# A change to a kernel

A Trainium2 kernel in raw Bass. Each change is traced through the code before it is run; then its result is given, and at the end why.

## The inputs

From the reference program:

~~~python
D_MODEL = 1024
BATCH = 1
SEQ = 512
DEPTH = 1
DEC_BATCH = 1
DEC_SEQ = 256
PAST_LEN = 128
SSM_EXPAND = 2
D_INNER = SSM_EXPAND * D_MODEL
SSM_HEAD_DIM = 64
SSM_HEADS = D_INNER // SSM_HEAD_DIM
SSM_GROUPS = 8
HEADS_PER_GROUP = SSM_HEADS // SSM_GROUPS
D_STATE = 128
CONV_K = 5
CHUNK = 128
CONV_CH = D_INNER + 2 * SSM_GROUPS * D_STATE
DT_MIN = 1e-3
DT_MAX = 1e-1
POOL_WIDTH = D_MODEL
POOL_WINDOWS = (2, 4, 8, 16)
POOL_GROUPS = len(POOL_WINDOWS)
POOL_GROUP_DIM = POOL_WIDTH // POOL_GROUPS
N_EXPERTS = 16
CAPACITY_FACTOR = 2
EXPERT_FF = 2816
EPS = 1e-6
IN_COLS = D_INNER + CONV_CH + 2 * SSM_HEADS + POOL_WIDTH + 2 * D_MODEL
kernel_name = "hybrid_ssd_pool_ec_encoder"
~~~

The reference program's inputs, by name, type and shape:

~~~text
x_prompt: float32 [1, 512, 1024]
x_sample: float32 [1, 256, 1024]
norm_mix_w: float32 [1, 1024]
w_in: float32 [1, 1024, 9280]
conv_w: float32 [1, 5, 4096]
conv_b: float32 [1, 4096]
dt_bias_f: float32 [1, 32]
dt_bias_b: float32 [1, 32]
a_log_f: float32 [1, 32]
a_log_b: float32 [1, 32]
d_skip: float32 [1, 32]
ssm_norm_w: float32 [1, 2048]
w_ssm_out: float32 [1, 2048, 1024]
w_pool: float32 [1, 4, 256, 256]
pool_scale: float32 [1, 1024]
w_o: float32 [1, 1024, 1024]
norm_ffn_w: float32 [1, 1024]
w_router: float32 [1, 1024, 16]
w_gate: float32 [1, 16, 1024, 2816]
w_up: float32 [1, 16, 1024, 2816]
w_down: float32 [1, 16, 2816, 1024]
norm_final_w: float32 [1024]
~~~

## The kernel

This version passes the check below. Parts that the changes do not touch are left out, as marked.

~~~python
from contextlib import ExitStack
import concourse.bass as bass
from concourse import mybir
F32 = mybir.dt.float32
F32R = mybir.dt.float32r
I32 = mybir.dt.int32
ALU = mybir.AluOpType
ACT = mybir.ActivationFunctionType
AX_X = mybir.AxisListType.X
SP, Pool, Activation, PE, DVE = (mybir.EngineType.SP, mybir.EngineType.Pool, mybir.EngineType.Activation,
                                 mybir.EngineType.PE, mybir.EngineType.DVE)
P = 128
D = 1024
KD = D // P
SEQS = (512, 256)
T = sum(SEQS)
NT = T // P
NTP = SEQS[0] // P
# ... lines 19 to 28 left out
WINDOWS = (2, 4, 8, 16)
PB = 8
POOL_IN = PB + SEQS[0] + 2 * PB + SEQS[1] + PB
E = 16
CAPS = tuple(2 * s // E for s in SEQS)
SLOTS = sum(CAPS)
FT = 2816 // P
UNITS = (2,) * 5 + (1,) + (2,) * 5 + (1,)
NU = len(UNITS)
RAW = 3
UT = max(UNITS)
TURN_AT = 5
UW = UT * P * (2 * KD + KD)
# ... lines 42 to 58 left out
    return nc.Fori(first, end, engines=[engine], hint_back_edge=True)
# ... lines 60 to 66 left out
class Alloc:
# ... lines 68 to 71 left out
    def sb(self, name, shape, dt=F32):
        return self.ctx.enter_context(self.nc.sbuf_tensor(name, shape, dt))
    def ps(self, name, shape):
        return self.ctx.enter_context(self.nc.psum_tensor(name, shape, F32))
# ... lines 76 to 80 left out
    def sems(self, *names):
        return [self.sem(n) for n in names]
def prepare(nc, A, cst, h_hi, h_lo, head_tab, acs):
    with ExitStack() as ctx:
# ... lines 85 to 108 left out
        m_x = a.sems(*[f"m_x{c}" for c in range(NT)])
        m_xT, m_small, m_const, m_acs = a.sems("m_xT", "m_small", "m_const", "m_acs")
        s_ssq, s_rstd, s_diag, s_bc, s_hT = a.sems("s_ssq", "s_rstd", "s_diag", "s_bc", "s_hT")
        s_dt, s_dve, s_act, s_cum, s_cumT, s_copy = a.sems("s_dt", "s_dve", "s_act", "s_cum", "s_cumT", "s_copy")
        s_hh = a.sem("s_hh")
        s_neg, s_absv, s_ones, s_dA, s_de = a.sems("s_neg", "s_absv", "s_ones", "s_dA", "s_de")
# ... lines 115 to 122 left out
        def _(sp):
# ... lines 124 to 133 left out
        def _(pool):
# ... lines 135 to 142 left out
        def _(act):
# ... lines 144 to 156 left out
            for k in range(KD):
                act.wait_ge(s_hT, k + 1)
                act.activation(h_hi[:, k, :], hT[:, k, :], ACT.Copy).then_inc(s_hh, 1)
            act.wait_ge(s_absv, 1)
            act.activation(e[:], e[:], ACT.Exp).then_inc(s_act, 1)
            for d, src in enumerate((p_bc, p_T)):
                act.wait_ge(s_cumT, d + 1)
                act.activation(acT[:, d].rearrange("r c l -> r (c l)"), src[0:G * H, 0:T], ACT.Copy).then_inc(s_copy, 1)
# ... lines 165 to 169 left out
        def _(pe):
# ... lines 171 to 193 left out
        def _(dve):
# ... lines 195 to 243 left out
def mixer(nc, A, cst, h_hi, h_lo, head_tab, acs, ys):
    with ExitStack() as ctx:
# ... lines 246 to 252 left out
        raw = a.sb("w_raw", [P, 2, KD * P])
# ... lines 254 to 282 left out
        m_par, s_ysp, s_wh, s_wl = a.sems("m_par", "s_ysp", "s_wh", "s_wl")
        s_raw = a.sems("s_raw0", "s_raw1")
        s_bc = a.sems(*[f"s_bc{i}" for i in range(DEC)])
        s_zero, s_go, s_hpar, s_cpar = a.sems("s_zero", "s_go", "s_hpar", "s_cpar")
        s_proj, s_pad, s_tap, s_conv, s_tanh, s_u = a.sems("s_proj", "s_pad", "s_tap", "s_conv", "s_tanh", "s_u")
        s_zt, s_zs = a.sems("s_zt", "s_zs")
        s_tr, s_xb, s_cbm, s_ct, s_xdt = a.sems("s_tr", "s_xb", "s_cbm", "s_ct", "s_xdt")
        s_ust, s_stm, s_st = a.sems("s_ust", "s_stm", "s_st")
        s_seg, s_exp, s_m, s_y = a.sems("s_seg", "s_exp", "s_m", "s_y")
        s_ycs, s_yc, s_yz = a.sems("s_ycs", "s_yc", "s_yz")
        s_sq, s_rs, s_yn, s_yt, s_yte = a.sems("s_sq", "s_rs", "s_yn", "s_yt", "s_yte")
        def is0(g):
            return isinstance(g, int) and g == 0
        def unit(g, m, half):
            return ((wx_hi, wx_lo) if m < 4 else (wz_hi, wz_lo))[half][:, m % 2, :]
        block = ctx.enter_context(nc.Block())
        @block.sync
        def _(sp):
            sp.dma_start(conv_tab[:], A["conv_tab"]).then_inc(m_par, 16)
            sp.dma_start(skip_tab[:], A["d_skip"]).then_inc(m_par, 16)
            def load(g, m):
                if not (is0(g) and m < 2):
                    sp.wait_ge(s_wl, 6 * g + (m - 1))
                src = A["w_x"][bass.ds(g, 1), m].rearrange("g p n -> p (g n)")
                sp.dma_start(raw[:, m % 2], src).then_inc(s_raw[m % 2], 16)
# ... lines 308 to 313 left out
        def _(pool):
            def load_bc(gs, c):
                if not (is0(gs) and c < DEC):
                    pool.wait_ge(s_y, 6 * gs + (c - DEC + 1))
                pool.dma_start(dec[:, c % DEC].rearrange("p d h l -> p (d h) l"),
                               acs[bass.ds(gs * 2 * H, 2 * H), c * P:(c + 1) * P].partition_broadcast(P))\
                    .then_inc(s_bc[c % DEC], 16)
            def ssd(gs):
# ... lines 322 to 327 left out
                for lo, hi in ((0, NTP), (NTP, NT)):
                    col = chunk_col(lo)
                    ins = pool.tensor_copy(ct[:, lo:hi, :].rearrange("p c n -> p (c n)"),
                                           u[:, 3, col:col + (hi - lo) * P])
# ... lines 332 to 357 left out
        def _(act):
            def high(g, m):
                act.wait_ge(s_raw[m % 2], 48 * g + 16 * (m // 2 + 1))
                if not is0(g) or m in (2, 3):
                    act.wait_ge(s_proj, 6 * g + (m - 3 if m < 2 else m - 1 if m < 4 else 0))
                act.activation(unit(g, m, 0), raw[:, m % 2], ACT.Copy).then_inc(s_wh, 1)
            def to_pad(g, j):
# ... lines 365 to 367 left out
                act.activation(pad[:, j % 2, 2:2 + SEQS[0]], pp[j % 2][:, 0:SEQS[0]], ACT.Copy)
                act.activation(pad[:, j % 2, 6 + SEQS[0]:6 + T], pp[j % 2][:, SEQS[0]:T], ACT.Copy)\
# ... lines 370 to 375 left out
            def tanh_z(g, j):
                lo, hi = (0, NTP) if j == 4 else (NTP, NT)
                act.wait_ge(s_proj, 6 * g + (j + 1))
                if not is0(g):
                    act.wait_ge(s_yz, 6 * g + (hi - NT))
                act.activation(zs[:, lo:hi, :].rearrange("p c w -> p (c w)"), pp[j % 2][:, 0:(hi - lo) * GW],
                               ACT.Tanh, scale=0.5).then_inc(s_zt, 1)
            def rows(gs, c):
# ... lines 384 to 387 left out
                act.activation(xtok[:, c, :], ptr[:, 0:2, :].rearrange("p a b -> p (a b)"), ACT.Copy)
                act.activation(btok[:, c, :], ptr[:, 2, :], ACT.Copy).then_inc(s_xb, 1)
# ... lines 390 to 407 left out
            def y_out(gy, c):
# ... lines 409 to 411 left out
                act.activation(yt[:, :, c * P:(c + 1) * P], pyt.rearrange("p (i n) -> p i n", i=2), ACT.Copy)\
                   .then_inc(s_yte, 1)
                if c == NT - 1:
                    act.wait_ge(s_yte, 6 * gy + NT)
                    act.dma_start(ys[bass.ds(gy, 1)].rearrange("o p i t -> p (o i) t"), yt[:]).then_inc(s_ysp, 16)
# ... lines 417 to 480 left out
        def _(pe):
            def project(g, n):
                j, part = divmod(n, 3) if n < 12 else ((4, n - 12) if n < 16 else (5, n - 16))
                last = part == (2, 2, 2, 2, 3, 1)[j]
                if part == 0:
# ... lines 486 to 489 left out
                    pe.wait_ge(s_wl, 6 * g + min(j + 1, 5) + (j >= 4))
# ... lines 491 to 581 left out
        def _(dve):
            def low(g, m):
                dve.wait_ge(s_wh, 6 * g + (m + 1))
                dve.tensor_tensor(unit(g, m, 1), raw[:, m % 2], unit(g, m, 0).bitcast(F32), ALU.subtract)\
                   .then_inc(s_wl, 1)
# ... lines 587 to 607 left out
            def gate(g, j):
                lo, hi = (0, NTP) if j == 4 else (NTP, NT)
                dve.wait_ge(s_zt, 2 * g + (j - 3))
                flat = zs[:, lo:hi, :].rearrange("p c w -> p (c w)")
                dve.scalar_tensor_tensor(out=flat, in0=flat, scalar=1.0, in1=pp[j % 2][:, 0:(hi - lo) * GW],
                                         op0=ALU.add, op1=ALU.mult).then_inc(s_zs, 1)
            def conv_params(g):
                if not is0(g):
                    dve.wait_ge(s_conv, 4 * g)
                dve.tensor_scalar(conv_par[:].unsqueeze(1), conv_tab[:, bass.ds(g, 1), :], 0.5, None, ALU.mult)\
                   .then_inc(s_cpar, 1)
                dve.wait_ge(s_cpar, g + 1)
            def head_params(gs):
# ... lines 621 to 623 left out
                dve.tensor_copy(skip[:].unsqueeze(1), skip_tab[:, bass.ds(gs, 1), :])
                dve.tensor_copy(head_par[:].rearrange("p k c x -> p (k c x)").unsqueeze(1),
                                head_tab[:].rearrange("p g k c x -> p g (k c x)")[:, bass.ds(gs, 1), :])\
# ... lines 627 to 655 left out
            N_YCS = sum(2 + (c in FWD_STATE) + (c in BWD_STATE) - 1 for c in range(NT))
# ... lines 657 to 746 left out
def ssm_out(nc, A, ys, ya):
    with ExitStack() as ctx:
# ... lines 749 to 751 left out
        raw = a.sb("ws_raw", [P, 2, KD * P])
# ... lines 753 to 755 left out
        m_nw, s_yh, s_yl, s_wh, s_wl, s_use, s_ev = a.sems(
            "o_nw", "o_yh", "o_yl", "o_wh", "o_wl", "o_use", "o_ev")
        s_y = a.sems("o_y0", "o_y1")
        s_raw = a.sems("o_raw0", "o_raw1")
        block = ctx.enter_context(nc.Block())
        @block.gpsimd
        def _(pool):
# ... lines 763 to 767 left out
        def _(sp):
            sp.dma_start(nw[:], A["ssm_norm"]).then_inc(m_nw, 16)
            with loop(nc, SP, 0, KD) as i:
                for half in range(2):
                    sp.wait_ge(s_wl, 2 * i + (half + 1))
                    src = A["w_s"][bass.ds(2 * i + half, 1)].rearrange("u p n -> p (u n)")
                    sp.dma_start(raw[:, half], src).then_inc(s_raw[half], 16)
        @block.scalar
        def _(act):
            def high(i):
                for half in range(2):
                    act.wait_ge(s_raw[half], 16 * i + 16)
                    act.wait_ge(s_use, 2 * i + (half + 1))
                    act.activation(w_hi[:, half], raw[:, half], ACT.Copy).then_inc(s_wh, 1)
            def tile(i, s, last=False):
# ... lines 783 to 785 left out
                act.activation(ya[:, bass.ds(i, 1), :].rearrange("p o t -> p (o t)"), po[s][:, 0:T], ACT.Copy)\
# ... lines 787 to 790 left out
            for g in range(G):
                act.wait_ge(s_y[g % 2], 16 * (g // 2 + 1))
                for i in range(2):
                    act.activation(y_hi[:, 2 * g + i, :], y_raw[:, g % 2, i, :], ACT.Copy,
# ... lines 795 to 801 left out
        def _(dve):
            def low(i):
                for half in range(2):
                    dve.wait_ge(s_wh, 2 * i + (half + 1))
                    dve.tensor_tensor(w_lo[:, half], raw[:, half], w_hi[:, half].bitcast(F32), ALU.subtract)\
                       .then_inc(s_wl, 1)
            dve.sem_inc(s_wl, 2)
# ... lines 809 to 819 left out
        def _(pe):
            pe.sem_inc(s_use, 2)
            with loop(nc, PE, 0, KD // 2) as it:
                for s in range(2):
                    i = 2 * it + s
                    pe.wait_ge(s_ev, i + 1)
                    for half in range(2):
                        pe.wait_ge(s_wl, 2 * i + (half + 3))
                        for k in range(KD):
                            kk = half * KD + k
                            pe.wait_ge(s_yl, kk + 1)
                            for n0, n1 in ((0, SEQS[0]), (SEQS[0], T)):
                                for j, (w, y) in enumerate(three(w_hi, w_lo, y_hi, y_lo)):
                                    mm = pe.matmul(po[s][:, n0:n1], w[:, half, k * P:(k + 1) * P], y[:, kk, n0:n1],
                                                   start=(kk == 0 and j == 0), stop=(kk == 2 * KD - 1 and j == 2))
                        mm.then_inc(s_use, 1)
def gates(nc, A, h_hi, h_lo, ya, m_hi, m_lo):
    with ExitStack() as ctx:
        a = Alloc(nc, ctx)
        raw = a.sb("wg_raw", [P, 2, KD * P])
# ... lines 840 to 849 left out
        m_ps, m_ic = a.sems("q_ps", "q_ic")
        s_raw = a.sems("q_raw0", "q_raw1")
        s_wh, s_wl, s_mm, s_ev, s_zero, s_win, s_cnt, s_pool, s_ph, s_pl = a.sems(
            "q_wh", "q_wl", "q_mm", "q_ev", "q_zero", "q_win", "q_cnt", "q_pool", "q_ph", "q_pl")
        s_half, s_ga, s_gb, s_m, s_mh, s_ml = a.sems("q_half", "q_ga", "q_gb", "q_m", "q_mh", "q_ml")
# ... lines 855 to 857 left out
        MAP = 5
# ... lines 859 to 866 left out
        def _(sp):
            sp.dma_start(pscale[:], A["pool_scale"]).then_inc(m_ps, 16)
            for m in range(TOTAL):
                q, j = divmod(m, NUN)
                if m >= 2:
                    sp.wait_ge(s_wl, m - 1)
                src = A["w_p"][q] if j == MAP else A["w_g"][q, j if j < MAP else j - 1]
                sp.dma_start(raw[:, m % 2, 0:width(m)], src).then_inc(s_raw[m % 2], 16)
# ... lines 875 to 879 left out
        def _(pe):
# ... lines 881 to 892 left out
            for q in range(NQ):
                for kind, i in ORDER:
                    pe.wait_ge(s_wl, m + 1)
# ... lines 896 to 905 left out
        def _(act):
            def high(m):
                if m >= TOTAL:
                    return
                act.wait_ge(s_raw[m % 2], 16 * (m // 2 + 1))
                if m >= 2:
                    act.wait_ge(s_mm, products(m - 2))
                act.activation(w_hi[:, m % 2, 0:width(m)], raw[:, m % 2, 0:width(m)], ACT.Copy).then_inc(s_wh, 1)
            def take(q, kind, i):
                n = 8 * q + ORDER.index((kind, i))
                act.wait_ge(s_mm, n + 1)
                src = pq[n % 4]
                if kind == U:
                    act.activation(up[:, i, PB:PB + SEQS[0]], src[:, 0:SEQS[0]], ACT.Copy)
                    ins = act.activation(up[:, i, 3 * PB + SEQS[0]:3 * PB + T], src[:, SEQS[0]:T], ACT.Copy)
                elif kind == MX:
                    ins = act.activation(mx[:, i, :], src[:, 0:T], ACT.Copy, scale=pscale[:, 2 * q + i:2 * q + i + 1])
                else:
                    ins = act.activation(tg[:, i, :], src[:, 0:T], ACT.Tanh, scale=0.5)
                ins.then_inc(s_ev, 1)
            def result(q):
                act.wait_ge(s_m, q + 1)
                act.activation(m_hi[:, 2 * q:2 * q + 2, :], mx[:], ACT.Copy).then_inc(s_mh, 1)
# ... lines 929 to 932 left out
            for q in range(NQ):
# ... lines 934 to 947 left out
                act.activation(pl_hi[:], pooled[:], ACT.Copy).then_inc(s_ph, 1)
# ... lines 949 to 961 left out
        def _(pool):
            pool.memset(up[:], 0.0).then_inc(s_zero, 1)
            done = 0
            for q in range(NQ):
# ... lines 966 to 968 left out
                src, length = up, POOL_IN
                for s in range(q + 1):
# ... lines 971 to 975 left out
                    pool.tensor_tensor(dst[:, :, 0:length], src[:, :, 0:length], src[:, :, shift:shift + length],
                                       ALU.add).then_inc(s_win, 1)
                    done += 1
                    src = dst
        @block.vector
        def _(dve):
            def low(m):
                if m >= TOTAL:
                    return
                dve.wait_ge(s_wh, m + 1)
                dve.tensor_tensor(w_lo[:, m % 2, 0:width(m)], raw[:, m % 2, 0:width(m)],
                                  w_hi[:, m % 2, 0:width(m)].bitcast(F32), ALU.subtract).then_inc(s_wl, 1)
            def pool_in(q):
# ... lines 989 to 992 left out
                src, half = win[q % 2], WINDOWS[q] // 2
                parts = ((0, SEQS[0], PB), (SEQS[0], T, 3 * PB))
                for lo, hi, border in parts:
                    n = hi - lo
                    ins = dve.tensor_tensor(pooled[:, :, lo:hi], src[:, :, lo + border - half:lo + border - half + n],
                                            icnt[:, lo:hi].unsqueeze(1).to_broadcast([P, 2, n]), ALU.mult)
                ins.then_inc(s_cnt, 1)
                dve.wait_ge(s_cnt, q + 1)
                for lo, hi, border in parts:
                    ins = dve.tensor_tensor(pooled[:, :, lo:hi], pooled[:, :, lo:hi],
                                            up[:, :, lo + border:hi + border], ALU.subtract)
# ... lines 1004 to 1042 left out
def residual(nc, A, cst, h_hi, h_lo, ya, m_hi, m_lo, h2, xa, prob):
    with ExitStack() as ctx:
# ... lines 1045 to 1065 left out
        m_c, s_woh, s_wol = a.sems("m_c", "r_woh", "r_wol")
        s_wo = a.sems(*[f"r_wo{k}" for k in range(KD)])
        s_x = a.sems("r_x0", "r_x1")
        s_xa = a.sems("r_xa0", "r_xa1")
        s_h2 = a.sems("r_h20", "r_h21")
        s_o, s_x2, s_sq, s_rs, s_h, s_t, s_ht, s_l, s_mx, s_e, s_den = a.sems(
# ... lines 1072 to 1074 left out
        def _(sp):
# ... lines 1076 to 1091 left out
        def _(pe):
# ... lines 1093 to 1125 left out
        def _(act):
# ... lines 1127 to 1129 left out
            for k in range(KD):
                act.wait_ge(s_wo[k], 16)
                act.activation(wo_hi[k], wo_raw[:, k], ACT.Copy).then_inc(s_woh, 1)
            for t in range(NT):
# ... lines 1134 to 1137 left out
                if t:
                    act.wait_ge(s_t, t)
                    if t > 2:
                        act.wait_ge(s_l, t - 2)
                    act.activation(hhT[:, (t - 1) % 2].rearrange("p k n -> p (k n)"), p_t[:], ACT.Copy)\
                       .then_inc(s_ht, 1)
            act.wait_ge(s_t, NT)
            act.wait_ge(s_l, NT - 2)
            act.activation(hhT[:, (NT - 1) % 2].rearrange("p k n -> p (k n)"), p_t[:], ACT.Copy).then_inc(s_ht, 1)
            act.wait_ge(s_mx, NT)
            for t in range(NT):
                softmax_exp(t)
        @block.gpsimd
        def _(pool):
            for t in range(NT):
                pool.wait_ge(s_sq, t + 1)
                rs = Steps(pool, s_rs, 2 * t)
                rs(pool.tensor_scalar(ssq[:, t:t + 1], ssq[:, t:t + 1], 1.0 / D, EPS, ALU.mult, ALU.add))
                rs(pool.tensor_tensor(rstd[:, t:t + 1], ssq[:, t:t + 1], neg_half[:, 0:1], ALU.pow))
        @block.vector
        def _(dve):
            def norm(t):
                dve.wait_ge(s_rs, 2 * t + 2)
                if t >= 2:
                    dve.wait_ge(s_t, t - 1)
                    dve.wait_ge(s_h2[t % 2], 16 * (t // 2))
                dve.scalar_tensor_tensor(out=hh[:, t % 2, :], in0=x2[:, t % 2, :], scalar=rstd[:, t:t + 1],
                                         in1=nffn[:], op0=ALU.mult, op1=ALU.mult).then_inc(s_h, 1)
            for k in range(KD):
                dve.wait_ge(s_woh, k + 1)
                dve.tensor_tensor(wo_lo[k], wo_raw[:, k], wo_hi[k].bitcast(F32), ALU.subtract)\
                   .then_inc(s_wol, 1)
            dve.wait_ge(m_c, 32)
            for t in range(NT):
                dve.wait_ge(s_x[t % 2], 16 * (t // 2 + 1))
                dve.wait_ge(s_o, t + 1)
                if t >= 2:
                    dve.wait_ge(s_xa[t % 2], 16 * (t // 2))
                    dve.wait_ge(s_sq, t - 1)
                    dve.wait_ge(s_h, t - 1)
                dve.tensor_tensor(x2[:, t % 2, :], p_o[t % 2][:], xin[:, t % 2, :], ALU.add).then_inc(s_x2, 1)
                norm(t)
            dve.wait_ge(s_l, NT)
            for t in range(NT):
                dve.tensor_reduce(mxl[:, t:t + 1], p_l[:, t * E:(t + 1) * E], AX_X, ALU.max, negate=True)\
                   .then_inc(s_mx, 1)
            dve.wait_ge(s_e, NT)
# ... lines 1185 to 1195 stand in the diff
        ident = cst[0]
        ROWS = 32 + E
        pblk = a.sb("pblk", [P, NTP, ROWS])
        pt = a.sb("pt", [ROWS, SEQS[0]])
        work = a.sb("work", [ROWS, SEQS[0]])
        tops = a.sb("tops", [ROWS, CAPS[0] // 8, 8])
        thr, cap, above = (a.sb(n, [ROWS, 1]) for n in ("thr", "cap", "above"))
        gt, eq, rank, one = (a.sb(n, [ROWS, SEQS[0]]) for n in ("gt", "eq", "rank", "one"))
        posT = a.sb("posT", [P, NTP, ROWS])
        slot1 = a.sb("slot1", [P, CAPS[0]])
        tokid = a.sb("tokid", [P, NT])
        oh_p = a.sb("oh_p", [P, NTP, E, CAPS[0]])
        oh_s = a.sb("oh_s", [P, NT - NTP, E, CAPS[1]])
        pairs = a.sb("pairs", [P, NT, E, 2])
        p_s = a.ps("c_ps", [P, 512])
        p_t = a.ps("c_pt_", [P, 512])
        p_l = a.ps("c_pl", [P, 512])
        m_c, s_c, s_pb, s_pt, s_ch, s_pos, s_posT, s_oh, s_ia, s_init = a.sems(
            "c_m", "c_c", "c_pb", "c_pt", "c_ch", "c_pos", "c_posT", "c_oh", "c_ia", "c_init")
        block = ctx.enter_context(nc.Block())
        @block.sync
        def _(sp):
# ... lines 1218 to 1224 stand in the diff
            for b in range(NTP):
                mm = pe.transpose(p_s[0:ROWS, b * P:(b + 1) * P], pblk[:, b, :], ident[:])
            mm.then_inc(s_pt, 1)
            pe.wait_ge(s_pos, 1)
            for b in range(NTP):
                mm = pe.transpose(p_t[:, b * ROWS:(b + 1) * ROWS], rank[:, b * P:(b + 1) * P], ident[0:ROWS, 0:ROWS])
            mm.then_inc(s_posT, 1)
            pe.wait_ge(s_oh, 1)
            for e in range(E):
                for b in range(NTP):
                    pe.matmul(p_l[0:CAPS[0], 2 * e:2 * e + 2], oh_p[:, b, e, :], pairs[:, b, e, :],
                              start=(b == 0), stop=(b == NTP - 1))
                for b in range(NT - NTP):
                    mm = pe.matmul(p_l[CAPS[0]:SLOTS, 2 * e:2 * e + 2], oh_s[:, b, e, :], pairs[:, NTP + b, e, :],
                                   start=(b == 0), stop=(b == NT - NTP - 1))
            mm.then_inc(s_ia, 1)
        @block.gpsimd
        def _(pool):
            pool.memset(one[:], 1.0)
            pool.memset(pblk[:], -1.0)
            pool.memset(thr[:], 0.0)
            pool.memset(cap[:], float(CAPS[1])).then_inc(s_init, 1)
            pool.wait_ge(s_init, 1)
            pool.memset(cap[0:32], float(CAPS[0])).then_inc(s_init, 1)
        @block.vector
        def _(dve):
            ch = Steps(dve, s_ch)
            dve.wait_ge(m_c, 32)
            dve.wait_ge(s_init, 2)
            dve.tensor_copy(pblk[:, :, 0:E], prob[:, 0:NTP, :])
            dve.tensor_copy(pblk[:, 0:NT - NTP, 32:ROWS], prob[:, NTP:NT, :]).then_inc(s_pb, 1)
            dve.tensor_copy(pairs[:, :, :, 0], tokid[:].unsqueeze(2).to_broadcast([P, NT, E]))
            dve.tensor_copy(pairs[:, :, :, 1], prob[:])
            dve.wait_ge(s_pt, 1)
            ch(dve.tensor_copy(pt[:], p_s[0:ROWS, :]))
            ch(dve.tensor_copy(work[:], pt[:]))
            for r in range(CAPS[0] // 8):
                ch(dve.max(tops[:, r, :], work[:]))
                if r < CAPS[0] // 8 - 1:
                    ch(dve.match_replace(work[:], tops[:, r, :], work[:], -2.0))
            dve.tensor_copy(thr[0:E, :], tops[0:E, CAPS[0] // 8 - 1, 7:8])
            ch(dve.tensor_copy(thr[32:ROWS, :], tops[32:ROWS, CAPS[1] // 8 - 1, 7:8]))
            ch(dve.tensor_scalar(gt[:], pt[:], thr[:], 0.0, ALU.is_gt, ALU.add, accum_out=above[:]))
            ch(dve.tensor_scalar(eq[:], pt[:], thr[:], None, ALU.is_equal))
            ch(dve.tensor_tensor_scan(rank[:], one[:], eq[:], 0.0, ALU.mult, ALU.add))
            ch(dve.tensor_tensor(above[:], cap[:], above[:], ALU.subtract))
            ch(dve.scalar_tensor_tensor(out=eq[:], in0=rank[:], scalar=above[:], in1=eq[:],
                                        op0=ALU.is_le, op1=ALU.mult))
            ch(dve.tensor_tensor(gt[:], gt[:], eq[:], ALU.add))
            ch(dve.tensor_tensor_scan(work[:], one[:], gt[:], 0.0, ALU.mult, ALU.add))
            dve.tensor_tensor(rank[:], work[:], gt[:], ALU.mult).then_inc(s_pos, 1)
            dve.wait_ge(s_posT, 1)
            ch(dve.tensor_copy(posT[:].rearrange("p b r -> p (b r)"), p_t[:, 0:NTP * ROWS]))
            for b in range(NTP):
                dve.tensor_tensor(oh_p[:, b], posT[:, b, 0:E].unsqueeze(2).to_broadcast([P, E, CAPS[0]]),
                                  slot1[:].unsqueeze(1).to_broadcast([P, E, CAPS[0]]), ALU.is_equal)
            for b in range(NT - NTP):
                ins = dve.tensor_tensor(oh_s[:, b], posT[:, b, 32:ROWS].unsqueeze(2).to_broadcast([P, E, CAPS[1]]),
                                        slot1[:, 0:CAPS[1]].unsqueeze(1).to_broadcast([P, E, CAPS[1]]), ALU.is_equal)
            ins.then_inc(s_oh, 1)
            dve.wait_ge(s_ia, 1)
            got = p_l[0:SLOTS, 0:2 * E].rearrange("p (e k) -> p e k", k=2)
            dve.tensor_copy(idx[:, 0:E], got[:, :, 0])
            dve.tensor_copy(idx[:, E:E + 1], got[:, 0:1, 0])
            dve.tensor_copy(aff[:], got[:, :, 1]).then_inc(s_c, 1)
            dve.wait_ge(s_c, 1)
def experts(nc, A, cst, raw, s_raw, h2, xa, idx, aff):
    with ExitStack() as ctx:
        a = Alloc(nc, ctx)
        ident = cst[0]
        wh = a.sb("wh", [P, 2, UW], F32R)
        wl = a.sb("wl", [P, 2, UW], F32R)
        idx_g = a.sb("idx_g", [SLOTS, 1], I32)
        idx_s = a.sb("idx_s", [SLOTS, 1], I32)
        aff_c = a.sb("aff_c", [SLOTS, 1])
        xe = a.sb("xe", [SLOTS, D])
        xh = a.sb("xh", [P, 2, KD * SLOTS], F32R)
        xl = a.sb("xl", [P, 2, KD * SLOTS], F32R)
        tg = a.sb("tg", [SLOTS, 2, UT * P])
        hid = a.sb("hid", [SLOTS, 2, UT * P])
        hh = a.sb("hid_hi", [P, 2, UT * SLOTS], F32R)
        hl = a.sb("hid_lo", [P, 2, UT * SLOTS], F32R)
        ye = a.sb("ye", [SLOTS, D])
        p_gu = [a.ps(f"p_gu{i}", [P, 512]) for i in range(2)]
        p_h = [a.ps(f"p_h{i}", [P, 512]) for i in range(2)]
        p_x = a.ps("p_x", [P, 1024])
        p_y = a.ps("p_y", [P, 1024])
        s_wh, s_wl, s_gu, s_dn, s_hid, s_t, s_hl, s_xl, s_ye, s_free = a.sems(
            "e_wh", "e_wl", "e_gu", "e_dn", "e_hid", "e_t", "e_hl", "e_xl", "e_ye", "e_free")
        s_tg, s_sg, s_hh, s_ig, s_is, s_g, s_xt, s_xh, s_sc, s_aff = a.sems(
            "e_tg", "e_sg", "e_hh", "e_ig", "e_is", "e_g", "e_xt", "e_xh", "e_sc", "e_aff")
# ... lines 1316 to 1324 stand in the diff
        def following(e, u):
            return (e + 1, 0) if u == NU - 1 else (e, u + 1)
        block = ctx.enter_context(nc.Block())
        @block.sync
# ... lines 1329 to 1337 stand in the diff
                for u in range(NU):
                    load(e, u)
        @block.gpsimd
        def _(pool):
            def gather(e):
                pool.tensor_copy(idx_g[:], idx[:, bass.ds(e, 1)]).then_inc(s_ig, 1)
                pool.wait_ge(s_ig, e + 1)
                pool.sem_inc(s_go, 1)
                pool.indirect_dma_start(xe[:], None, h2, bass.IndirectOffsetOnAxis(ap=idx_g[:, 0:1], axis=0))\
                    .then_inc(s_g, 16)
            def scatter(e):
                pool.tensor_copy(idx_s[:], idx[:, bass.ds(e, 1)]).then_inc(s_is, 1)
                pool.wait_ge(s_is, e + 1)
                pool.wait_ge(s_ye, e + 2)
                pool.sem_inc(s_go, 1)
                pool.indirect_dma_start(xa, bass.IndirectOffsetOnAxis(ap=idx_s[:, 0:1], axis=0), ye[:], None,
                                        compute_op=ALU.add).then_inc(s_sc, 16)
                pool.wait_ge(s_sc, 16 * e + 16)
                pool.sem_inc(s_free, 1)
            pool.sem_inc(s_free, 1)
            gather(0)
            pool.wait_ge(s_xt, 1)
            gather(1)
            with loop(nc, Pool, 0, E - 2) as e:
                pool.wait_ge(s_xt, e + 2)
                gather(e + 2)
                scatter(e)
            scatter(E - 2)
            scatter(E - 1)
            pool.wait_ge(s_g, 16 * E)
        @block.scalar
# ... lines 1369 to 1381 stand in the diff
            def result(e):
                act.wait_ge(s_ye, e + 1)
                act.activation(aff_c[:], aff[:, bass.ds(e, 1)], ACT.Copy).then_inc(s_aff, 1)
                act.wait_ge(s_aff, e + 1)
                act.wait_ge(s_dn, NU * e + (NU + 2))
                act.wait_ge(s_free, e + 1)
                act.activation(ye[:], p_y[0:SLOTS, :], ACT.Copy, scale=aff_c[:]).then_inc(s_ye, 1)
            def unit(e, u, ahead=None, done=None):
                n = NU * e + u
                nt = UNITS[u]
                if ahead:
                    high(*ahead, 0)
                    high(*ahead, 1)
                act.wait_ge(s_gu, n + 3)
                act.wait_ge(s_hid, n + 1)
                act.activation(tg[:, u % 2, 0:nt * P], p_gu[u % 2][0:SLOTS, 0:nt * P], ACT.Tanh, scale=0.5)\
                   .then_inc(s_tg, 1)
                if ahead:
                    high(*ahead, 2)
                if done is not None:
                    result(done)
                act.wait_ge(s_t, n + 3)
                act.wait_ge(s_dn, n + 1)
                act.activation(hh[:, u % 2, 0:nt * SLOTS], p_h[u % 2][:, 0:nt * SLOTS], ACT.Copy)\
                   .then_inc(s_hh, 1)
            def expert(e, side, last):
                for u in range(1, NU):
                    unit(e, u, None if last and u == NU - 1 else following(e, u))
                    if u == TURN_AT and not last:
                        tokens(e + 1, 1 - side)
                if last:
                    result(e)
                else:
                    unit(e + 1, 0, following(e + 1, 0), done=e)
            act.sem_inc(s_ye, 1)
            act.sem_inc(s_wh, W0)
            tokens(0, 0)
            for k in range(3):
                high(0, 0, k)
            unit(0, 0, following(0, 0))
            with loop(nc, Activation, 0, E // 2 - 1) as pair:
                expert(2 * pair, 0, False)
                expert(2 * pair + 1, 1, False)
            expert(E - 2, 0, False)
            expert(E - 1, 1, True)
        @block.vector
        def _(dve):
            def low(e, u, k):
# ... lines 1430 to 1436 stand in the diff
                dve.tensor_tensor(tiles(xl[:, side, :]), turned, tiles(xh[:, side, :].bitcast(F32)),
                                  ALU.subtract).then_inc(s_xl, 1)
            def unit(e, u, ahead=None):
                n = NU * e + u
                nt = UNITS[u]
                w = nt * P
                if ahead:
                    low(*ahead, 0)
                    low(*ahead, 1)
                dve.wait_ge(s_tg, n + 1)
                dve.scalar_tensor_tensor(out=tg[:, u % 2, 0:w], in0=tg[:, u % 2, 0:w], scalar=1.0,
                                         in1=p_gu[u % 2][0:SLOTS, 0:w], op0=ALU.add, op1=ALU.mult)\
                   .then_inc(s_sg, 1)
                dve.wait_ge(s_sg, n + 1)
                dve.wait_ge(s_t, n + 1)
                dve.scalar_tensor_tensor(out=hid[:, u % 2, 0:w], in0=tg[:, u % 2, 0:w], scalar=0.5,
                                         in1=p_gu[u % 2][0:SLOTS, w:2 * w], op0=ALU.mult, op1=ALU.mult)\
                   .then_inc(s_hid, 1)
                if ahead:
                    low(*ahead, 2)
                dve.wait_ge(s_hh, n + 1)
                dve.tensor_tensor(hl[:, u % 2, 0:nt * SLOTS], p_h[u % 2][:, 0:nt * SLOTS],
                                  hh[:, u % 2, 0:nt * SLOTS].bitcast(F32), ALU.subtract).then_inc(s_hl, 1)
            def expert(e, side, last):
                for u in range(1, NU):
                    unit(e, u, None if last and u == NU - 1 else following(e, u))
                    if u == TURN_AT and not last:
                        tokens(e + 1, 1 - side)
                if not last:
                    unit(e + 1, 0, following(e + 1, 0))
            dve.sem_inc(s_wl, W0)
            dve.sem_inc(s_hid, 2)
            dve.sem_inc(s_hl, 2)
            dve.sem_inc(s_xl, 1)
            tokens(0, 0)
            for k in range(3):
                low(0, 0, k)
            unit(0, 0, following(0, 0))
            with loop(nc, DVE, 0, E // 2 - 1) as pair:
                expert(2 * pair, 0, False)
                expert(2 * pair + 1, 1, False)
            expert(E - 2, 0, False)
            expert(E - 1, 1, True)
        @block.tensor
        def _(pe):
            def gate_up(e, u, side, half):
                n = NU * e + u
                pe.wait_ge(s_wl, 3 * n + (W0 + half + 1))
                if half == 0:
# ... lines 1486 to 1488 left out
                w = 2 * UNITS[u] * P
                for k in range(half * KD // 2, (half + 1) * KD // 2):
                    for i, (xx, ww) in enumerate(((xh, wh), (xl, wh), (xh, wl))):
# ... lines 1492 to 1494 left out
                if half == 1:
                    mm.then_inc(s_gu, 1)
            def turn(e, u):
                n = NU * e + u
                pe.wait_ge(s_hid, n + 3)
                pe.wait_ge(s_hl, n + 1)
                for i in range(UNITS[u]):
# ... lines 1502 to 1504 left out
            def down(e, u):
                n = NU * e + u
                nt = UNITS[u]
# ... lines 1508 to 1510 left out
                pe.wait_ge(s_wl, 3 * n + (W0 + 3))
                for i in range(nt):
                    for half in range(2):
                        for j, (hx, ww) in enumerate(((hh, wh), (hl, wh), (hh, wl))):
                            c0 = DOWN + i * D + half * 512
                            mm = pe.matmul(p_y[0:SLOTS, half * 512:(half + 1) * 512],
                                           hx[:, u % 2, i * SLOTS:(i + 1) * SLOTS], ww[:, u % 2, c0:c0 + 512],
                                           start=(u == 0 and i == 0 and j == 0),
                                           stop=(u == NU - 1 and i == nt - 1 and j == 2))
# ... lines 1520 to 1527 left out
            def expert(e, side, last):
                for u in range(NU):
                    ahead = None if last and u == NU - 1 else following(e, u)
                    to = 1 - side if u == NU - 1 else side
                    if ahead:
                        gate_up(*ahead, to, 0)
                    turn(e, u)
                    if ahead:
                        gate_up(*ahead, to, 1)
# ... lines 1537 to 1550 left out
def final(nc, A, cst, xa, outs):
    with ExitStack() as ctx:
# ... lines 1553 to 1555 left out
        o = a.sb("of", [P, NT, D])
# ... lines 1557 to 1560 left out
        s_x = a.sems(*[f"f_x{t}" for t in range(NT)])
        s_n, s_sq, s_rs, s_o, s_out = a.sems("f_n", "f_sq", "f_rs", "f_o", "f_out")
        block = ctx.enter_context(nc.Block())
        @block.sync
        def _(sp):
# ... lines 1566 to 1572 left out
            sp.wait_ge(s_out, 16 * NT)
        @block.scalar
        def _(act):
            for t in range(NT):
                act.wait_ge(s_x[t], 16)
                if t:
                    act.wait_ge(s_sq, t)
                act.activation(sq[:], x[:, t, :], ACT.Square, accum_out=ssq[:, t:t + 1]).then_inc(s_sq, 1)
        @block.gpsimd
        def _(pool):
            for t in range(NT):
                pool.wait_ge(s_sq, t + 1)
                rs = Steps(pool, s_rs, 2 * t)
                rs(pool.tensor_scalar(ssq[:, t:t + 1], ssq[:, t:t + 1], 1.0 / D, EPS, ALU.mult, ALU.add))
                rs(pool.tensor_tensor(rstd[:, t:t + 1], ssq[:, t:t + 1], neg_half[:, 0:1], ALU.pow))
        @block.vector
        def _(dve):
            dve.wait_ge(s_n, 16)
            for t in range(NT):
                dve.wait_ge(s_x[t], 16)
                dve.wait_ge(s_rs, 2 * t + 2)
                dve.scalar_tensor_tensor(out=o[:, t, :], in0=x[:, t, :], scalar=rstd[:, t:t + 1], in1=nfin[:],
                                         op0=ALU.mult, op1=ALU.mult).then_inc(s_o, 1)
def build(nc, A, outs):
    acs = nc.dram_tensor("acs", (G * 2 * H, T), F32).ap()
    ys = nc.dram_tensor("ys", (G, P, 2, T), F32).ap()
    h2 = nc.dram_tensor("h2", (T, D), F32).ap()
    xa = nc.dram_tensor("xa", (T, D), F32).ap()
    with ExitStack() as ctx:
        a = Alloc(nc, ctx)
        cst = [a.sb(n, [P, P]) for n in ("ident", "tri_f", "tri_b", "ones")] + [a.sb("neg_half", [P, NT])]
        idx = a.sb("idx", [SLOTS, E + 1], I32)
        aff = a.sb("aff", [SLOTS, E])
        prob = a.sb("prob", [P, NT, E])
        with ExitStack() as front:
            f = Alloc(nc, front)
            h_hi, h_lo = (f.sb(n, [P, KD, T], F32R) for n in ("h_hi", "h_lo"))
            with ExitStack() as ssd:
                head_tab = Alloc(nc, ssd).sb("head_tab", [P, G, 5, NT, 2 * H])
                prepare(nc, A, cst, h_hi, h_lo, head_tab, acs)
                mixer(nc, A, cst, h_hi, h_lo, head_tab, acs, ys)
            ya = f.sb("ya", [P, KD, T])
            ssm_out(nc, A, ys, ya)
            m_hi, m_lo = (f.sb(n, [P, KD, T], F32R) for n in ("m_hi", "m_lo"))
            gates(nc, A, h_hi, h_lo, ya, m_hi, m_lo)
# ... lines 1618 to 1625 stand in the diff
def kernel(**inputs):
    import numpy as np
    import concourse.bacc as _bacc
    from concourse import mybir as _mybir
    from concourse.bass_utils import run_bass_kernel_spmd as _run
    w = {k: np.asarray(v) for k, v in inputs.items()}
    x = np.concatenate([w["x_prompt"][0], w["x_sample"][0]])
    w_in = w["w_in"][0].reshape(KD, P, -1).transpose(1, 0, 2)
    di = G * GW
    o_x, o_B, o_C = di, 2 * di, 2 * di + G * P
    o_dt = o_C + G * P
    o_u, o_ga, o_gb = o_dt + NH, o_dt + NH + D, o_dt + NH + 2 * D
    z = w_in[:, :, :di].reshape(P, KD, G, GW)
    xs = w_in[:, :, o_x:o_B].reshape(P, KD, G, 2, P)
    b = w_in[:, :, o_B:o_C].reshape(P, KD, G, 1, P)
    c = w_in[:, :, o_C:o_dt].reshape(P, KD, G, 1, P)
    dtw = w_in[:, :, o_dt:o_u].reshape(P, KD, 2, G, H)
    pool_in = [w_in[:, :, o:o + D].reshape(P, KD, NQ, 2, P) for o in (o_u, o_ga, o_gb)]
    def by_head(f, bk):
        return np.stack([f, bk]).reshape(2, G, H).transpose(1, 0, 2).reshape(NH)
    taps = np.concatenate([w["conv_w"][0], w["conv_b"]])
    def tiles(a, off, n):
        return a[:, off:off + G * n * P].reshape(-1, G, n, P)
    cx, cb, cc = tiles(taps, 0, 2), tiles(taps, di, 1), tiles(taps, di + G * P, 1)
    conv_tab = np.concatenate([cx, cb, cc], axis=2).transpose(3, 1, 2, 0).reshape(P, G, -1)
    nw = w["ssm_norm_w"][0].reshape(G, 2, P).transpose(2, 0, 1)
    skip = np.broadcast_to(w["d_skip"][0].reshape(1, G, H), (P, G, H))
    gate = w["w_gate"][0].reshape(E, KD, P, FT, P)
    up = w["w_up"][0].reshape(E, KD, P, FT, P)
    down = w["w_down"][0].reshape(E, FT, P, D)
    w_e = np.empty((E, P * FT * P * 3 * KD), np.float32)
    t0 = at = 0
    for nt in UNITS:
# ... lines 1659 to 1665 stand in the diff
    tri = np.tri(P, dtype=np.float32)
    counts = []
    for win in WINDOWS:
        for s in SEQS:
            pos = np.arange(s)
            n = np.clip(pos + win - win // 2, 0, s) - np.clip(pos - win // 2, 0, s)
            counts.append(1.0 / n)
    arrays = {
        "x": x.reshape(NT, P, D),
        "xT": x.T.reshape(KD, P, T).transpose(1, 0, 2),
        "norm_mix": w["norm_mix_w"][0].reshape(KD, P).T,
        "w_dt": dtw.transpose(0, 1, 3, 2, 4).reshape(P, KD, NH),
        "dt_bias": by_head(w["dt_bias_f"][0], w["dt_bias_b"][0]),
        "a_log": by_head(w["a_log_f"][0], w["a_log_b"][0]),
        "w_x": np.concatenate([np.concatenate([xs, b, c], axis=3).transpose(2, 3, 0, 1, 4).reshape(G, 4, P, -1),
                               z.reshape(P, 2, KD // 2, G, GW).transpose(3, 1, 0, 2, 4).reshape(G, 2, P, -1)],
                              axis=1),
        "conv_tab": conv_tab,
        "d_skip": skip,
        "ssm_norm": nw.reshape(P, 2 * G),
        "w_g": np.concatenate(pool_in, axis=3).transpose(2, 3, 0, 1, 4).reshape(NQ, 6, P, -1),
        "w_s": w["w_ssm_out"][0].reshape(2, KD, P, KD, P).transpose(3, 0, 2, 1, 4).reshape(2 * KD, P, -1),
        "w_p": w["w_pool"][0].reshape(NQ, 2, P, 2 * P).transpose(0, 2, 1, 3).reshape(NQ, P, -1),
        "pool_scale": w["pool_scale"][0].reshape(KD, P).T,
        "w_o": w["w_o"][0].reshape(KD, P, D),
        "norm_ffn": w["norm_ffn_w"][0],
        "w_router": w["w_router"][0].reshape(KD, P, E).transpose(1, 0, 2),
        "w_e": w_e,
        "norm_final": w["norm_final_w"],
        "ident": np.eye(P, dtype=np.float32),
        "tri_f": tri.T,
        "tri_b": tri,
        "icnt": np.concatenate(counts).reshape(NQ, T).astype(np.float32),
        "slot1": np.arange(1, CAPS[0] + 1, dtype=np.float32),
        "tokid": np.arange(T, dtype=np.float32).reshape(NT, P).T,
    }
    nc = _bacc.Bacc("TRN2", target_bir_lowering=False, num_devices=1)
    arrays = {f"in_{k}": np.ascontiguousarray(v) for k, v in arrays.items()}
    A = {k[3:]: nc.dram_tensor(k, v.shape, _mybir.dt.from_np(v.dtype), kind="ExternalInput").ap()
         for k, v in arrays.items()}
    outs = [nc.dram_tensor(f"out_{i}", (1, s, D), F32, kind="ExternalOutput").ap() for i, s in enumerate(SEQS)]
    build(nc, A, outs)
    r = _run(nc, [arrays], core_ids=[0])
    return tuple(r.results[0][f"out_{i}"] for i in range(len(SEQS)))
~~~

## The check

Each version is built for the chip and then run in the instruction-level simulator with its race detector on. The run must end, and the outputs must be finite and agree with the reference within bounds. A version can fail by a data race, a semaphore race, a deadlock, NaN or inf, wrong values, a read of memory that it has not written, or a refusal by the build. The simulator fills memory that was never written with NaN and refuses most reads of bytes that still belong to an earlier tile.

## Change 1, to the kernel above

~~~diff
--- before.py
+++ after.py
@@ -1185,11 +1185,14 @@
             dve.reciprocal(den[:], den[:]).then_inc(s_den, 1)
             dve.wait_ge(s_den, 1)
             dve.tensor_tensor(prob[:], prob[:], den[:].unsqueeze(2).to_broadcast([P, NT, E]), ALU.mult)
-def load_unit(sp, A, raw, s_raw, e, u):
-    w = UNITS[u] * P * 3 * KD
-    at = sum(UNITS[:u]) * P * 3 * KD * P
-    src = A["w_e"][bass.ds(e, 1), at:at + w * P].rearrange("e (p n) -> p (e n)", p=P)
-    sp.dma_start(raw[:, u % RAW, 0:w], src).then_inc(s_raw[u % RAW], 16)
+def pieces(nt):
+    gu, dn = nt * P * 2 * KD, nt * P * KD
+    return ((0, gu // 2, 0), (gu // 2, gu, gu // 2), (gu, gu + dn, UT * P * 2 * KD))
+def load_piece(sp, A, raw, s_raw, e, u, k):
+    lo, hi, _ = pieces(UNITS[u])[k]
+    at = (sum(UNITS[:u]) * P * 3 * KD + lo) * P
+    src = A["w_e"][bass.ds(e, 1), at:at + (hi - lo) * P].rearrange("e (p n) -> p (e n)", p=P)
+    sp.dma_start(raw[:, u % RAW, k, 0:hi - lo], src).then_inc(s_raw[u % RAW][k], 16)
 def choose(nc, A, cst, prob, raw, s_raw, idx, aff):
     with ExitStack() as ctx:
         a = Alloc(nc, ctx)
@@ -1218,7 +1221,8 @@
             sp.dma_start(slot1[:], A["slot1"].partition_broadcast(P)).then_inc(m_c, 16)
             sp.dma_start(tokid[:], A["tokid"]).then_inc(m_c, 16)
             for u in range(RAW):
-                load_unit(sp, A, raw, s_raw, 0, u)
+                for k in range(3):
+                    load_piece(sp, A, raw, s_raw, 0, u, k)
         @block.tensor
         def _(pe):
             pe.wait_ge(s_pb, 1)
@@ -1316,9 +1320,6 @@
         s_go = a.sem("e_go")
         W0 = 3 * RAW
         DOWN = UT * P * 2 * KD
-        def pieces(nt):
-            gu, dn = nt * P * 2 * KD, nt * P * KD
-            return ((0, gu // 2, 0), (gu // 2, gu, gu // 2), (gu, gu + dn, DOWN))
         def tiles(ap):
             return ap.rearrange("p (k s) -> p k s", k=KD)
         turned = p_x[:].rearrange("p (k s) -> p k s", k=KD)[:, :, 0:SLOTS]
@@ -1329,9 +1330,10 @@
         def _(sp):
             def load(e, u):
                 n = NU * e + u
-                sp.wait_ge(s_wh, 3 * n + 3)
-                sp.wait_ge(s_wl, 3 * n + 3)
-                load_unit(sp, A, raw, s_raw, e, u)
+                for k in range(3):
+                    sp.wait_ge(s_wh, 3 * n + k + 1)
+                    sp.wait_ge(s_wl, 3 * n + k + 1)
+                    load_piece(sp, A, raw, s_raw, e, u, k)
             for u in range(RAW, NU):
                 load(0, u)
             with loop(nc, SP, 1, E) as e:
@@ -1369,13 +1371,13 @@
         def _(act):
             def high(e, u, k):
                 n = NU * e + u
+                act.wait_ge(s_raw[u % RAW][k], (16 * NU // RAW) * e + 16 * (u // RAW + 1))
                 if k == 0:
-                    act.wait_ge(s_raw[u % RAW], (16 * NU // RAW) * e + 16 * (u // RAW + 1))
                     act.wait_ge(s_gu, n + 1)
                 if k == 2:
                     act.wait_ge(s_dn, n + 1)
                 lo, hi, at = pieces(UNITS[u])[k]
-                act.activation(wh[:, u % 2, at:at + hi - lo], raw[:, u % RAW, lo:hi], ACT.Copy).then_inc(s_wh, 1)
+                act.activation(wh[:, u % 2, at:at + hi - lo], raw[:, u % RAW, k, 0:hi - lo], ACT.Copy).then_inc(s_wh, 1)
             def tokens(e, side):
                 act.wait_ge(s_xt, e + 1)
                 act.activation(tiles(xh[:, side, :]), turned, ACT.Copy).then_inc(s_xh, 1)
@@ -1430,7 +1432,7 @@
                 lo, hi, at = pieces(UNITS[u])[k]
                 to = slice(at, at + hi - lo)
                 dve.wait_ge(s_wh, 3 * (NU * e + u) + (W0 + k + 1))
-                dve.tensor_tensor(wl[:, u % 2, to], raw[:, u % RAW, lo:hi], wh[:, u % 2, to].bitcast(F32),
+                dve.tensor_tensor(wl[:, u % 2, to], raw[:, u % RAW, k, 0:hi - lo], wh[:, u % 2, to].bitcast(F32),
                                   ALU.subtract).then_inc(s_wl, 1)
             def tokens(e, side):
                 dve.wait_ge(s_xh, e + 1)
@@ -1618,8 +1620,8 @@
             residual(nc, A, cst, h_hi, h_lo, ya, m_hi, m_lo, h2, xa, prob)
         with ExitStack() as late:
             l = Alloc(nc, late)
-            raw = l.sb("raw", [P, RAW, UW])
-            s_raw = l.sems(*[f"e_raw{i}" for i in range(RAW)])
+            raw = l.sb("raw", [P, RAW, 3, UW // 3])
+            s_raw = [l.sems(*[f"e_raw{i}_{k}" for k in range(3)]) for i in range(RAW)]
             choose(nc, A, cst, prob, raw, s_raw, idx, aff)
             experts(nc, A, cst, raw, s_raw, h2, xa, idx, aff)
         final(nc, A, cst, xa, outs)
@@ -1659,7 +1661,8 @@
         gu = np.stack([gate[:, :, :, t0:t0 + nt], up[:, :, :, t0:t0 + nt]], axis=3)
         gu = gu.transpose(0, 2, 1, 3, 4, 5).reshape(E, P, -1)
         dn = down[:, t0:t0 + nt].transpose(0, 2, 1, 3).reshape(E, P, -1)
-        unit = np.concatenate([gu, dn], axis=2).reshape(E, -1)
+        half = gu.shape[2] // 2
+        unit = np.concatenate([a.reshape(E, -1) for a in (gu[:, :, :half], gu[:, :, half:], dn)], axis=1)
         w_e[:, at:at + unit.shape[1]] = unit
         at += unit.shape[1]
         t0 += nt
~~~

### Trace

**1. Diff in order.**
- `load_unit` becomes module-level `pieces(nt)` and `load_piece(..., k)`. It touches DRAM `w_e`, `raw[:, u % RAW, k, ...]` and semaphore `s_raw[u % RAW][k]`.
- `choose`, SP: nine piece loads replace three unit loads.
- `experts`: the local `pieces` goes; `DOWN` stays.
- SP `load`: waits on `s_wh` and `s_wl` per piece, with thresholds `3 * n + k + 1`.
- ACT `high`: the `s_raw` wait runs for every k; the read is `raw[:, u % RAW, k, 0:hi - lo]`.
- DVE `low`: same new read.
- `late`: `raw` is `[P, RAW, 3, UW // 3]`; `s_raw` is 3 lists of 3.
- Host: `w_e` is packed piece by piece.

**2. Shapes and space.** UT = 2, KD = 8, so UW = 2·128·24 = 6144 and UW // 3 = 2048. `raw` holds 3·3·2048 = 18432 floats per partition, the same as 3·6144, so no bytes are added.
For nt = 2, gu = 4096 and dn = 2048: pieces are (0, 2048, 0), (2048, 4096, 2048), (4096, 6144, 4096), each 2048 wide. For nt = 1, gu = 2048 and dn = 1024: (0, 1024, 0), (1024, 2048, 1024), (2048, 3072, 4096), each 1024 wide. Every piece fits its 2048-wide row, and `0:hi - lo` bounds both the write and the reads, so the unwritten tail of a narrow unit is never read.

**3. Names.** `pieces` uses UT, P, KD, all module constants; its third offset is `UT * P * 2 * KD` = 4096, equal to the old `DOWN`. `DOWN` is still assigned for `down`. The printed calls of `load_unit` were the two replaced ones. `l.sems(...)` returns a list, so `s_raw[u % RAW][k]` is a semaphore in `choose` and `experts` alike. The names `e_raw0_0` to `e_raw2_2` are distinct from the other printed ones. Six more semaphores are used. If no earlier function gave its semaphores back, the printed names would come to roughly 180, against the 256 on the core, of which some are reserved; the allocator's own lines are left out.

**4. Does the DRAM layout agree with the loader?** On the host, `gu` is reshaped to `(E, P, -1)`; the axes behind the flat one are KD, gate/up, nt, P, so `half` splits KD into first and last four. Each of `gu[:, :, :half]`, `gu[:, :, half:]` and `dn` is flattened partition-major and the three are joined. For nt = 2 the piece starts inside the unit are 0, 2048·128 and 4096·128. The loader starts at `(sum(UNITS[:u]) * P * 3 * KD + lo) * P`, that is unit base plus lo·128: the same three numbers. For u = 5 (nt = 1), the base is 10·128·24·128 and the piece starts are 0, 1024·128, 2048·128; the host parts are 128·1024 long each. Unit u = 6 starts at 11·128·24·128, and the host's `at` advanced by 128·3072 for u = 5, which is one 128·24·128. They agree. The loader's `e (p n) -> p (e n)` with p = 128 gives row p the contiguous hi − lo floats of partition p. The comprehension variable `a` is local to it and harms no other name.

**5. Do contents reach the same `wh` columns?** `high` writes `wh[:, u % 2, at:at + hi - lo]` with the old `at` values. Previously piece k was columns lo:hi of the unit's row [gu | dn]; now it is those same columns loaded separately. The matmul operands in `wh` and `wl` keep their values. Operand widths match, 2048 = 2048 or 1024 = 1024, all SBUF fp32 in and F32R out as before.

**6. Are the `s_raw` thresholds reached, and by whom?** Each slot-piece gets one DMA of +16 per unit with that u % 3. The threshold is 64·e + 16·(u // 3 + 1). First: e = 0, u = 0 needs 16, from `choose`. For u = 3 it needs 32, from `load(0, 3)`. Last of e = 0: u = 9, 64. For e = 1, u = 0: 80, the fifth load of that slot. For e = 15, u = 11: 960 + 64 = 1024, the 64th and last. 12 divides by 3, so no slot drifts between experts.
The hazard in the DMA page is two transfers in flight sharing one semaphore, where early engine completions fill the count. Can that occur here? The next load of slot-piece (s, k) is issued only after `high` of the previous occupant, which itself waited for the full count. One transfer at a time per semaphore. Splitting by k was needed for that: three pieces in flight on one counter would have mixed, and they do not share one.

**7. Is a piece overwritten too early?** ACT starts with `act.sem_inc(s_wh, W0)`, W0 = 9, and DVE does likewise with `s_wl`. After `high` of unit m piece k, `s_wh` = 9 + 3m + k + 1. Loading unit n reuses unit n − 3: 9 + 3(n − 3) + k + 1 = 3n + k + 1, exactly SP's threshold. Trip n = 3, k = 0: needs 10, unit 0 piece 0. Middle, n = 12 (e = 1, u = 0), k = 1: needs 38 = 9 + 27 + 2, unit 9 piece 1. Last, n = 191, k = 2: 576 = 9 + 564 + 3, unit 188 piece 2. `s_wl` gives the same. The order 0, 1, 2 holds because both `unit` bodies call `(*ahead, 0)`, `(*ahead, 1)`, `(*ahead, 2)`, and ACT and DVE queues are strict FIFO with increments on the producing instruction. So both readers have finished before the DMA is issued. Only ACT raises `s_wh` and only DVE raises `s_wl`, so no other increment can meet these waits.

**8. Does `low` see landed data?** It waits `s_wh >= 3n + 9 + k + 1`, which `high(n, k)` raises after its own `s_raw[...][k]` wait. In the old code one wait at k = 0 covered all three pieces; here the wait stands above `if k == 0`, so k = 1 and k = 2 are covered too.

**9. Can the finer waits form a cycle?** `high(n, 2)` needs piece 2 of unit n, which needs `high` and `low` of (n − 3, 2). Formerly `high(n, 0)` already needed these. Each new demand is weaker or later than an old one, and SP's in-order issue 0, 1, 2 follows the order in which ACT and DVE release. At the start nine pieces are already on their way from `choose`. No cycle appears.

**10. DMA form.** 128 partitions, 8 KiB or 4 KiB contiguous per row, on SP: far below 65,535 descriptors per engine, and the destination's partition is dim 0 only. `choose` ends with loads possibly in flight into `raw`, which lives in `late` past `experts`; the per-piece waits cover them.

**11. Weighing.** No fault was found. The riskiest new access is ACT's read of `raw[:, u % RAW, k, 0:hi - lo]` for k = 1 and 2, closed by `act.wait_ge(s_raw[u % RAW][k], ...)` on every k; its reuse is closed by `sp.wait_ge(s_wl, 3 * n + k + 1)`. What remains is the omitted lines, such as the allocator. The forecast is that the version passes.

Verdict before the run: it passes the check (chance of passing: 94 in 100).

### Result

The version passed the check. It also gave the right result on a Trainium2 chip.

## Why change 1 passed

A near version failed with a data race:

~~~text
RaceCondition: Single-core race (core 0)
WRITE(raw) without proper synchronization with prior op READ(raw) which is DVE instruction #1056, but this WRITE is only synchronized with DVE instructions through #1055. The current op is SDMA packets on HWDGE queue of SP (qSPDynamicHW) engines 0,1,2,3,4,5,6,7,8,9,10,11,12,13,14,15 (#164 on engine 0).
Prior Instruction I-8573 : DVE TensorTensor wait:S[e_wh]>=R[DVE_tmp_8570] out=[dt.float32r@wl_set+7168:[[12288, 128], [1, 1024]]] in=[dt.float32@raw_set+13312:[[18432, 128], [1, 1024]], dt.float32@wh_set+7168:[[12288, 128], [1, 1024]]] op=AluOpType.subtract  update:S[e_wl]++1
[cut]
~~~

From that version to this one:

~~~diff
--- before.py
+++ after.py
@@ -1193,5 +1193,5 @@
     at = (sum(UNITS[:u]) * P * 3 * KD + lo) * P
     src = A["w_e"][bass.ds(e, 1), at:at + (hi - lo) * P].rearrange("e (p n) -> p (e n)", p=P)
-    sp.dma_start(raw[:, u % RAW, lo:hi], src).then_inc(s_raw[u % RAW][k], 16)
+    sp.dma_start(raw[:, u % RAW, k, 0:hi - lo], src).then_inc(s_raw[u % RAW][k], 16)
 def choose(nc, A, cst, prob, raw, s_raw, idx, aff):
     with ExitStack() as ctx:
@@ -1378,5 +1378,5 @@
                     act.wait_ge(s_dn, n + 1)
                 lo, hi, at = pieces(UNITS[u])[k]
-                act.activation(wh[:, u % 2, at:at + hi - lo], raw[:, u % RAW, lo:hi], ACT.Copy).then_inc(s_wh, 1)
+                act.activation(wh[:, u % 2, at:at + hi - lo], raw[:, u % RAW, k, 0:hi - lo], ACT.Copy).then_inc(s_wh, 1)
             def tokens(e, side):
                 act.wait_ge(s_xt, e + 1)
@@ -1433,5 +1433,5 @@
                 to = slice(at, at + hi - lo)
                 dve.wait_ge(s_wh, 3 * (NU * e + u) + (W0 + k + 1))
-                dve.tensor_tensor(wl[:, u % 2, to], raw[:, u % RAW, lo:hi], wh[:, u % 2, to].bitcast(F32),
+                dve.tensor_tensor(wl[:, u % 2, to], raw[:, u % RAW, k, 0:hi - lo], wh[:, u % 2, to].bitcast(F32),
                                   ALU.subtract).then_inc(s_wl, 1)
             def tokens(e, side):
@@ -1621,5 +1621,5 @@
         with ExitStack() as late:
             l = Alloc(nc, late)
-            raw = l.sb("raw", [P, RAW, UW])
+            raw = l.sb("raw", [P, RAW, 3, UW // 3])
             s_raw = [l.sems(*[f"e_raw{i}_{k}" for k in range(3)]) for i in range(RAW)]
             choose(nc, A, cst, prob, raw, s_raw, idx, aff)
~~~

The riskiest point is reusing a ring slot when unit widths differ. `UNITS` has narrow units at u = 5 and 11, both in slot 2. `load` releases piece by piece: `sp.wait_ge(s_wl, 3 * n + k + 1)` covers only pieces up to k of unit n − 3.

That is enough only if piece k overlaps no later piece of the slot's previous unit. `raw[:, u % RAW, k, 0:hi - lo]`, with `raw` as `[P, RAW, 3, UW // 3]`, makes it so: each piece number has its own 2048-wide row, and a narrow piece fills the first half of it.

The near version used `lo:hi` in one row. A narrow unit's pieces lie at 0:1024, 1024:2048 and 2048:3072; a wide unit's at 0:2048, 2048:4096 and 4096:6144. A wide piece 0 therefore overwrites the narrow piece 1, having waited only for piece 0.

The message fits: `raw_set+13312` is 2·6144 + 1024 with 1024 elements, a narrow unit's piece 1 in slot 2. The write was ordered through #1055, one short of that read, #1056. Likely the load is u = 8 after u = 5, or u = 2 of the next expert after u = 11; the message does not say which.

The rule, from code and message: where only waits release a ring slot, as here, they must cover every reader of the bytes overwritten.

The trace in hindsight. The forecast was right. Step 7 decided it: its thresholds recount correctly (10, 38 and 576). It rests, though, on each load overwriting only its own predecessor's piece k, and it takes that as given. Step 2 holds the facts that make it true, 2048-wide rows and narrow pieces of 1024, but asks only whether pieces fit and whether a tail is read. No step compares a narrow unit's byte ranges with those of the wide unit that follows in the slot, which is exactly where the near version failed. Step 3's semaphore total and step 11 rested partly on the omitted allocator lines; the result settles that doubt for this build.

To carry over. When a ring slot's release is split from whole units into pieces and unit sizes differ, compare the byte range of each new piece with every piece of the slot's previous occupant. A per-piece wait suffices only if it covers the readers of every old piece overlapped, as it does when a new piece overlaps only the old piece of its own number.
